# A change to a kernel

A Trainium2 kernel in raw Bass. Each change is traced through the code before it is run; then its result is given, and at the end why.

## The inputs

From the reference program:

~~~python
D_MODEL = 1024
BATCH = 1
SEQ = 512
DEPTH = 2
DEC_BATCH = 8
DEC_SEQ = 8
PAST_LEN = 1024
PAGE_SIZE = 128
HEAD_DIM = 64
GLA_HEADS = D_MODEL // 256
GLA_DV = 64
GLA_DK = 32
GLA_RANK = 16
GLA_TAU = 16.0
HGRN_HEADS = D_MODEL // 256
HGRN_DK = 64
HGRN_DV = 64
ATT_HEADS = D_MODEL // 128
DILATED_GROUPS = ((128, 1), (512, 4), (2048, 16))
WINDOW_MAX = 2048
ROT_DIM = HEAD_DIM // 4
ROPE_THETA = 500000.0
CHUNK = 64
D_FF = 2816
N_EXPERTS = 8
TOP_K = 2
D_FF_EXPERT = 1408
EPS = 1e-6
MIX_WIDTH = GLA_HEADS * GLA_DV + HGRN_HEADS * HGRN_DV + ATT_HEADS * HEAD_DIM
IN_SPLITS = (
    GLA_HEADS * GLA_DK,
    GLA_HEADS * GLA_DK,
    GLA_HEADS * GLA_DV,
    GLA_RANK,
    GLA_HEADS * GLA_DV,
    HGRN_HEADS * HGRN_DK,
    HGRN_HEADS * HGRN_DK,
    HGRN_HEADS * HGRN_DV,
    HGRN_HEADS * HGRN_DV,
    ATT_HEADS * HEAD_DIM,
    ATT_HEADS * HEAD_DIM,
    ATT_HEADS * HEAD_DIM,
)
N_IN = sum(IN_SPLITS)
N_DENSE = (DEPTH + 1) // 2
N_MOE = DEPTH // 2
~~~

The reference program's inputs, by name, type and shape:

~~~text
x_prompt: float32 [1, 512, 1024]
x_sample: float32 [8, 8, 1024]
state_gla: float32 [2, 8, 4, 32, 64]
state_hgrn: float32 [2, 8, 4, 64, 64]
cache_k_win: float32 [2, 8, 1024, 8, 64]
cache_v_win: float32 [2, 8, 1024, 8, 64]
norm_mix_g: float32 [2, 1024]
w_in: float32 [2, 1024, 3344]
gla_w_gate_up: float32 [2, 16, 128]
gla_b_gate: float32 [2, 128]
gla_norm_g: float32 [2, 64]
hgrn_lb_logits: float32 [2, 256]
hgrn_norm_g: float32 [2, 64]
attn_q_norm_g: float32 [2, 64]
attn_k_norm_g: float32 [2, 64]
w_out: float32 [2, 1024, 1024]
norm_ffn_g: float32 [2, 1024]
ffn_w_gate: float32 [1, 1024, 2816]
ffn_w_up: float32 [1, 1024, 2816]
ffn_w_down: float32 [1, 2816, 1024]
moe_w_router: float32 [1, 1024, 8]
moe_w_gate: float32 [1, 8, 1024, 1408]
moe_w_up: float32 [1, 8, 1024, 1408]
moe_w_down: float32 [1, 8, 1408, 1024]
~~~

## The kernel

This version passes the check below. Parts that the changes do not touch are left out, as marked.

~~~python
from contextlib import ExitStack
import numpy as np
import concourse.bass as bass
from concourse import mybir
F32 = mybir.dt.float32
F32R = mybir.dt.float32r
U32 = mybir.dt.uint32
ALU = mybir.AluOpType
ACT = mybir.ActivationFunctionType
AX = mybir.AxisListType
P = 128
D_MODEL, SEQ, DEPTH, NB, DEC, PAST = 1024, 512, 2, 8, 8, 1024
NS = NB * DEC
T = SEQ + NS
HALF = T // 2
KC = D_MODEL // P
TT = SEQ // P
EPS = 1e-6
HEADS_A = HEADS_B = 4
DK_A, DK_B, DV, DH = 32, 64, 64, 64
# ... lines 21 to 23 left out
FE = 11
EXPERTS = (2, 8)
# ... lines 26 to 28 left out
R = 6
SLOT = FE * P
# ... lines 31 to 48 left out
NFEAT = sum(HAS_W)
NV = 8
U_IN = NV + NFEAT
U_OUT = KC
U_EXP = 2 * FE + KC
RING0 = [0, U_IN + U_OUT + EXPERTS[0] * U_EXP]
NVU = NV - 2
UD0 = [0, NVU + U_OUT + EXPERTS[0] * U_EXP]
UD_ITEMS = UD0[1] + NVU + U_OUT
# ... lines 58 to 64 left out
N_ROW = 1 + SUB
ITEM_AT = {x: n for n, x in enumerate(ITEMS)}
CAP = 160
N_EXP = 8
# ... lines 69 to 86 stand in the diff
          ("mask8", NS), ("ident", P), ("bones", P),
          ("rot", P), ("reset", T), ("maskb", NB), ("riota", 8), ("before", P), ("slots", MAX_ITEMS), ("tokens", TT + 1), ("heads4", 4), ("heads2", 2),
          ("to_row", P + BLK - 1), ("of_row16", P), ("of_row8", NS)]
COFF, _o = {}, 0
# ... lines 91 to 160 left out
    return np.ascontiguousarray(np.concatenate([c[n].astype(np.float32) for n, _ in CONSTS], 1))
def build(nc, d):
    ctx = ExitStack()
    with ctx:
        def sb(name, cols):
            return ctx.enter_context(nc.sbuf_tensor(name, [P, cols], F32))
        def sem(name):
            return ctx.enter_context(nc.semaphore(name))
        def tiles(ap, n):
            return ap.rearrange("p (n t) -> p n t", n=n)
        X = tiles(sb("residual", KC * T), KC)
        ring = tiles(sb("weight_ring", R * SLOT), R)
        C = sb("constants", NCONST)
        const = {n: C[:, o:o + w] for n, (o, w) in COFF.items()}
# ... lines 175 to 178 left out
        item_tab = ctx.enter_context(nc.sbuf_tensor("item_table", [1, MAX_ITEMS + 2], mybir.dt.int32))
        N_LIN, N_SCR = 13 * T, 12736
        N_PROJ = 7 * T
        with ExitStack() as over:
            over.enter_context(nc.sbuf_tensor("below_proj_1", [P, (TT + 1) * D_MODEL + N_LIN], F32))
            Ph = tiles(over.enter_context(nc.sbuf_tensor("proj_in_hi", [P, KC * T], F32R)), KC)
            over.enter_context(nc.sbuf_tensor("below_proj_2", [P, 8 * T + N_PROJ], F32))
            Pl = tiles(over.enter_context(nc.sbuf_tensor("proj_in_lo", [P, KC * T], F32R)), KC)
            Uh, Ul = (tiles(over.enter_context(nc.sbuf_tensor(n, [P, 2 * 1024], F32R)), 2) for n in ("proj_weights_hi", "proj_weights_lo"))
        with ExitStack() as over:
            Hh, Hl = (tiles(over.enter_context(nc.sbuf_tensor(n, [P, KC * T], F32R)), KC) for n in ("ffn_in_hi", "ffn_in_lo"))
# ... lines 190 to 195 stand in the diff
        G = tiles(LIN[:, 9 * T:13 * T], 4)
        H = tiles(sb("normed_or_mixed", KC * T), KC)
        mix = H
        qk_ = sb("attn_qk", 8 * T)
        QK = tiles(qk_, 8)
        SCR = sb("scratch", N_SCR)
# ... lines 202 to 204 left out
        def carve(base, *sizes):
            out, o = [], 0
            for s in sizes:
                out.append(base[:, o:o + s])
                o += s
            return out
# ... lines 211 to 255 left out
        N_STEP = TT * (AH // 2)
        PTs = tiles(pt_, 2)
        Os = LIN[:, 7168:7168 + P]
        Qs = LIN[:, 6144:7168].rearrange("p (b h q) -> p b h q", b=NB, h=4)
# ... lines 260 to 278 stand in the diff
        xd = nc.dram_tensor("normed_rows", (T + CAP, D_MODEL), F32, kind="Internal").ap()
        tab = nc.dram_tensor("slot_table", ((MAX_ITEMS + 1) * CAP, 2), U32, kind="Internal").ap()
        ps = ctx.enter_context(nc.psum_tensor("ps", [P, 8, 512], F32))
        def pair(k):
# ... lines 283 to 285 left out
        router_in = sem("router_in")
        x_in, c_in, rest_in, w_land = [sem(f"x_in{i}") for i in range(4)], sem("vectors_in"), sem("consts_in"), [sem(f"weights_in{i}") for i in range(R)]
        s0_in = [sem("gla_state_in"), sem("hgrn_state_in")]
        piece_in = [sem(f"cache_piece_in{i}") for i in range(NPC)]
        stored_s, shifted = sem("states_out"), sem("caches_shifted")
        stored_kv = sem("new_kv_out")
        lb_exp, lb_ready, eps_ready, kt_zero = (sem(n) for n in ("lb_exp", "lb_ready", "eps_ready", "kt_zeroed"))
        sq_ready, sq_used, rinv_ready, h_ready = (sem(n) for n in ("sq_ready", "sq_used", "rinv_ready", "h_ready"))
        h_odd = sem("odd_h_lo_ready")
        v_ready, v_half = sem("v_ready"), sem("v_product")
        unit_done, pe_job, act_job, dve_job = (sem(n) for n in ("unit_done", "pe_job", "act_job", "dve_job"))
        out_evac = sem("out_evac")
        dch, ach = sem("dve_chain"), sem("act_chain")
        lf_abs, lf_ready = sem("lf_abs"), sem("logf_ready")
# ... lines 300 to 304 left out
        e_ready, at_done, ats_done = (sem(n) for n in (
            "in_block_rows", "in_block_spread", "in_block_spread_samples"))
        upd_done, s_ready, vbd_ready, vbd_used, supd_done, sn_ready = (sem(n) for n in (
            "upd_done", "s_ready", "vbd_ready", "vbd_used", "supd_done", "sn_ready"))
        o_done, osq_ready, oss_done, orinv_ready, mixl_ready = (sem(n) for n in (
            "o_done", "osq_ready", "oss_done", "orinv_ready", "mixl_ready"))
        sc_done, sc_free, mx_ready, p_ready, pn_ready, pt_ps, pt_ready, pv_done, mixc_ready = (sem(n) for n in (
            "sc_done", "sc_free", "mx_ready", "p_ready", "pn_ready", "pt_ps", "pt_ready", "pv_done", "mixc_ready"))
        qs_ready, spv_half, os_ready, os_turned = (sem(n) for n in ("qs_ready", "spv_half", "sample_out_ready", "sample_out_turned"))
        ssc_done, ssc_free, smx_ready, sp_ready, spt_ps, spt_ready, spv_done, smix_ready = (sem(n) for n in (
            "ssc_done", "ssc_free", "smx_ready", "sp_ready", "spt_ps", "spt_ready", "spv_done", "smix_ready"))
        sig_ready = sem("sig_ready")
        pf_ready, phi_ready, uhi_ready, u_split = (sem(n) for n in (
            "proj_float_ready", "proj_hi_ready", "proj_weights_hi_ready", "proj_weights_split"))
        hf_ready, hhi_ready, whi_ready, w_split, prod_ready, hidhi_ready, hidlo_ready = (sem(n) for n in (
            "h_float_ready", "h_hi_ready", "weights_hi_ready", "weights_split", "hidden_float", "hidden_hi", "hidden_lo"))
        xtok_ps, xtok_ready, htok_ps, htok_ready, rexp, rexp_done, chosen, ranked, coded, items_ready = (
            sem(n) for n in ("xtok_ps", "xtok_ready", "htok_ps", "htok_ready", "gate_diff", "gate_exp", "chosen", "ranked",
                             "coded", "items_ready"))
        lt_done, lt_ready, rl_done = sem("logits_by_expert"), sem("logits_by_expert_copied"), sem("logits_done")
        spare_in, xd_in, tab_in = sem("spare_rows_in"), sem("normed_rows_out"), sem("slot_table_filled")
# ... lines 326 to 334 stand in the diff
        def pf_ffn(L):
            return PF0[L] + U_OUT
        released = []
        for L in range(DEPTH):
            for half in range(2):
# ... lines 340 to 346 stand in the diff
            n = piece_order.index((b, part))
            return L * len(piece_order) + n, n % NPC
        last_piece, piece_count = {}, {}
        uses, user = [0] * NPC, [None] * NPC
        for L in range(DEPTH):
            for b, part in piece_order:
                m, slot = cache_piece(L, b, part)
# ... lines 354 to 357 left out
        def piece_landed(eng, L, b, part):
            m, slot = cache_piece(L, b, part)
            eng.wait_ge(piece_in[slot], 16 * piece_count[m])
            return pieces[slot]
        Y_FIRST = 16 * (TT + 1 + 1)
# ... lines 363 to 366 left out
        def _(sp):
# ... lines 368 to 386 left out
            for L in range(DEPTH):
# ... lines 388 to 405 left out
                for u in range(U_OUT):
# ... lines 407 to 410 left out
                    if u == R - 1:
# ... lines 412 to 417 left out
                        for at, (b, part) in enumerate(piece_order):
# ... lines 419 to 422 left out
                            m, slot = cache_piece(L, b, part)
                            if at >= NPC:
                                _, bb, pp = last_piece[m]
                                sp.wait_ge((ssc_done, ssc_done, spv_half, spv_done)[pp], L * NB + bb + 1)
                            if part < 2:
                                sp.dma_start(tiles(pieces[slot], 2), d["kcache"][L, b][:, 2 * part:2 * part + 2]).then_inc(piece_in[slot], 16)
                            else:
                                k = 4 * (part - 2)
                                sp.dma_start(tiles(pieces[slot], 4), d["vcache"][L, b][:, k:k + 4]).then_inc(piece_in[slot], 16)
# ... lines 432 to 434 left out
                with sp.Fori(0, EXPERTS[L]) as e:
                    for j in range(U_EXP):
                        s = (base_ring + j) % R
                        sp.wait_ge(unit_done, e * U_EXP + (base_ud + j - R + 1))
                        if j < 2 * FE:
                            src = d["w_gu"][bass.ds(e * (2 * FE) + j, 1)].rearrange("o p c -> (o p) c")
                            sp.dma_start(ring[:, s, 0:1024], src).then_inc(w_land[s], 16)
                            if j % 2 == 0 and j < 20:
                                shift(e * 5 + (3 + j // 4), (j // 2) % 2)
                        else:
                            src = d["w_dn"][bass.ds(e * KC + (j - 2 * FE), 1)].rearrange("o p c -> (o p) c")
# ... lines 446 to 451 stand in the diff
                sp.dma_start(d["y"][tt * P:tt * P + rows], X_tok[0:rows, tt, :]).then_inc(y_first, 16)
            for tt in range(TT + 1):
# ... lines 454 to 473 stand in the diff
        def _(pool):
            pool.wait_ge(rest_in, 16)
            for L in range(DEPTH):
                for c in range(KC):
                    pool.wait_ge(phi_ready, L * KC + c + 1)
                    nc.gpsimd.tensor_tensor(Pl[:, c, :], sq[:, c % 4, :], Ph[:, c, :], ALU.subtract).then_inc(h_ready, 1)
                for u in range(2):
                    pool.wait_ge(*released[RING0[L] + U_IN + u - R])
# ... lines 482 to 572 left out
            def load_slots(rows):
                for st, w in PART:
                    pool.dma_start(got[st][0:w], rows(st * P, w)).then_inc(rows_in, 16)
            def fetch():
                for st, w in PART:
                    nc.gpsimd.indirect_dma_start(XT[st][0:w], None, xd, by_rows(got[st][0:w, 0:1])).then_inc(x_land, 16)
            def add_rows(done):
                for st, w in PART:
                    nc.gpsimd.indirect_dma_start(d["y"], by_rows(put[st][0:w, 0:1]), YT[st][0:w], None,
                                                 compute_op=ALU.add).then_inc(done, 16)
# ... lines 583 to 590 left out
            load_slots(lambda o, w: tab[o:o + w])
            pool.wait_ge(rows_in, 32)
            pool.wait_ge(xd_in, 16 * (TT + 1))
            fetch()
# ... lines 595 to 623 stand in the diff
        @block.scalar
        def _(act):
            chain = [0]
            def link(op):
# ... lines 628 to 630 left out
            def norm(k, buf, out, wait_x, between=lambda c: None):
                for c in range(KC):
# ... lines 633 to 636 left out
                    nc.scalar.activation(buf[:, c % 4, :], X[:, c, :], ACT.Square).then_inc(sq_ready, 1)
                act.wait_ge(sq_used, KC * k + KC)
                link(nc.scalar.activation(split(out), pair(0), ACT.Ln, bias=eps_col, scale=1.0 / D_MODEL))
                nc.scalar.activation(out, out, ACT.Exp, scale=-0.5).then_inc(rinv_ready, 1)
# ... lines 641 to 644 left out
            for L in range(DEPTH):
# ... lines 646 to 663 left out
                for n in range(10):
# ... lines 665 to 668 left out
                    half, tt = n // 5, n % 5
# ... lines 670 to 674 left out
                for n, (kind, i) in enumerate(JOBS):
# ... lines 676 to 686 left out
                    src = pair((n + 1) % 4)
# ... lines 688 to 816 left out
                if L == 0:
# ... lines 818 to 821 left out
                    for e in range(EXPERTS[0]):
# ... lines 823 to 825 left out
                        for j in range(U_EXP):
# ... lines 827 to 829 left out
                            if j < 2 * FE and j % 2 == 0:
                                act.wait_ge(unit_done, e * U_EXP + (ud_ffn(0) + j + 1))
                                if i >= 2:
                                    act.wait_ge(prod_ready, e * FE + (i - 1))
                                nc.scalar.activation(split(ft[:, i % 2, :]), pair(j % 4), ACT.Silu).then_inc(sig_ready, 1)
                            elif j < 2 * FE:
                                act.wait_ge(prod_ready, e * FE + (i + 1))
                                nc.scalar.activation(hidh[:, i, :], ft[:, 2 + i % 2, :], ACT.Copy).then_inc(hidhi_ready, 1)
            for tt in range(TT + 1):
                rows = P if tt < TT else NS
                act.wait_ge(xtok_ps, tt + 1)
                k = 2 + 2 * (tt % 3)
                nc.scalar.activation(X_tok[0:rows, tt, :].rearrange("p (a c) -> p a c", a=2), ps[0:rows, k:k + 2, :],
                                     ACT.Copy).then_inc(xtok_ready, 1)
            act.wait_ge(stored_kv, 2 * 16 * (2 + 2 * NB))
            for tt in range(TT + 1):
                rows = P if tt < TT else NS
                act.wait_ge(htok_ps, tt + 1)
                k = 2 * (tt % 2)
                nc.scalar.activation(H_tok[0:rows, tt, :].rearrange("p (a c) -> p a c", a=2), ps[0:rows, 4 + k:6 + k, :],
# ... lines 850 to 890 stand in the diff
                for a in range(2):
                    op = nc.tensor.matmul(out_pair[:, a, :], w, rhs[:, a * HALF:a * HALF + HALF], start=k == 0, stop=k == kn - 1)
                return op
            def gemm3(out, w, r, k, kn):
                for n, (x, y) in enumerate(((w[0], r[0]), (w[0], r[1]), (w[1], r[0]))):
                    op = nc.tensor.matmul(out, x, y, start=k == 0 and n == 0, stop=k == kn - 1 and n == 2)
                return op
            def landed(n):
                pe.wait_ge(w_land[n % R], 16 * (n // R + 1))
                return ring[:, n % R, :]
            def split_unit(n, kn):
                L = n >= RING0[1]
                u = n - RING0[L]
                pe.wait_ge(u_split, L * U_IN + u + 1)
# ... lines 905 to 913 left out
            for L in range(DEPTH):
# ... lines 915 to 973 left out
                        nc.tensor.transpose(ps[:, 1, c * P:c * P + P], kd[:, c * P:c * P + P], const["ident"])
# ... lines 975 to 977 left out
                    nc.tensor.transpose(ps[0:NS, KDS_BANK[ct], o:o + P], kd[:, SEQ:T], const["ident"]).then_inc(kdt_ps, 1)
# ... lines 979 to 1136 left out
                                op = nc.tensor.transpose(ps[:, 4 + h, kb * P:kb * P + P], Pp[i][:, h, kb * P:kb * P + P], const["ident"])
# ... lines 1138 to 1148 left out
                            nc.tensor.transpose(ps[:, 3 + c // 4, (c % 4) * P:(c % 4) * P + P], Ps[:, q, c:PAST:8], const["ident"])
                        nc.tensor.transpose(ps[0:NS, 5, 0:P], Ps[:, q, PAST:PAST + NS], const["ident"]).then_inc(spt_ps, 1)
                    if b >= 2:
                        pe.wait_ge(os_ready, NB * L + b - 1)
                        nc.tensor.transpose(ps[:, 6 + b % 2, 0:P], Os, const["ident"]).then_inc(os_turned, 1)
# ... lines 1154 to 1200 left out
                def ffn_products(j, k, kn, w):
                    src = (Hh, Hl) if j < 2 * FE else (hidh, hidl)
# ... lines 1203 to 1264 left out
                op = nc.tensor.transpose(ps[0:rows, 2, tt * 8:tt * 8 + 8], LT[:, tt * P:tt * P + rows], const["ident"][0:8, 0:8])
# ... lines 1266 to 1270 left out
            nc.tensor.matmul(ps[:, 0, 0:40], const["before"], M, start=True, stop=True, skip_group_check=True)
            for t2 in range(TT + 1):
                n = TT + 1 - t2
                op = nc.tensor.matmul(ps[:, 0, t2 * 8 + 8:48].rearrange("p (n e) -> p n e", e=8), const["ones"],
                                      M[:, t2 * 8:t2 * 8 + 8].rearrange("p (o e) -> p o e", o=1).to_broadcast([P, n, 8]),
                                      start=False, stop=True, skip_group_check=True)
            op.then_inc(ranked, 1)
# ... lines 1278 to 1328 stand in the diff
            n_chain = [0]
            def link(op):
                op.then_inc(dch, 1)
                n_chain[0] += 1
# ... lines 1333 to 1338 left out
            v.tensor_tensor(LB[:, 26:28], l1, LB[:, 28:30], ALU.subtract).then_inc(lb_ready, 1)
# ... lines 1340 to 1355 left out
            for L in range(DEPTH):
# ... lines 1357 to 1371 left out
                for n, (kind, i) in enumerate(JOBS):
# ... lines 1373 to 1384 left out
                    src = pair((n + 1) % 4)
# ... lines 1386 to 1643 left out
            lg, eq, first, second, both, code = t3(0), t3(40), t3(95), t3(135), t3(176), t3(216)
# ... lines 1645 to 1689 left out
            of_item = RW[0:1, 320 + MAX_ITEMS * 8:320 + MAX_ITEMS * 9]
            link(v.tensor_reduce(of_item, tab, AX.X, ALU.add))
            link(v.tensor_scalar(of_item, of_item, float(N_EXP - 1), None, ALU.min))
            v.tensor_copy(item_tab[0:1, 0:MAX_ITEMS], of_item)
# ... lines 1694 to 1708 stand in the diff
        k, n = w.shape
        return f(w.reshape(k // P, P, n // P, P).transpose(2, 1, 0, 3).reshape(n // P, P, k))
    out = {"consts": shape_constants()}
    no_slots = np.zeros(((MAX_ITEMS + 1) * CAP, 2), np.uint32)
# ... lines 1713 to 1731 left out
    out["w_out"] = np.stack([unit(i["w_out"][L]) for L in range(DEPTH)])
    half = FE * P
    gates, ups, downs = [], [], []
    for h in range(2):
# ... lines 1736 to 1745 stand in the diff
    out["lb_logits"] = f(i["hgrn_lb_logits"].reshape(DEPTH, 2, P).transpose(2, 0, 1).reshape(P, 4))
    cols = []
    for L in range(DEPTH):
        cols += [i["norm_mix_g"][L].reshape(KC, P).T, i["norm_ffn_g"][L].reshape(KC, P).T, i["gla_b_gate"][L].reshape(P, 1)]
# ... lines 1750 to 1786 left out
~~~

## The check

Each version is built for the chip and then run in the instruction-level simulator with its race detector on. The run must end, and the outputs must be finite and agree with the reference within bounds. A version can fail by a data race, a semaphore race, a deadlock, NaN or inf, wrong values, a read of memory that it has not written, or a refusal by the build. The simulator fills memory that was never written with NaN and refuses most reads of bytes that still belong to an earlier tile. The race detector takes semaphore waits and drains, with what follows from them, as order. Queue order serves between TensorE's matmuls and transposes, except in the row-tile case below; on another engine it does not order a compute instruction's write after an earlier compute instruction's read, whatever the distance. It also counts as data races, when nothing orders them, two engines on one PSUM bank and 32-partition quadrant, reads included; two matmuls from different row tiles of one tiling mode into one bank and quadrant; and two Pool instructions in which different Q7 cores both read or both write the same 16 partitions, the cores being counted from each operand's start partition. A wait on an engine's compute instruction covers its earlier compute instructions. Most reads of SBUF or PSUM bytes last written under another tensor's name are refused, padding included.

## Change 1, to the kernel above

~~~diff
--- before.py
+++ after.py
@@ -69,18 +69,19 @@
 PER_EXP = -(-T // CAP)
 MAX_ITEMS = N_EXP + 2 * T // CAP
 CAP2 = CAP - P
-UNITS = []
-for _f in range(FE + 1):
-    if _f < FE:
-        UNITS += [("gate", _f), ("up", _f)]
-    if _f >= 1:
-        UNITS.append(("down", _f - 1))
-U_ITEM = len(UNITS)
+CH = FE * P // 4
+HID = 2 * CH
+TURNED = (range(0, HID // P), range(HID // P, FE))
+U_FIRST = 2 * KC + len(TURNED[0])
+U_BODY = 2 * KC + FE
+NR = 9
+NW = 3
+assert U_BODY % NR == 0 and U_FIRST % NW == 0 and (U_BODY - U_FIRST) % R == 0
+UNIT_WIDTH = [4 * CH] * KC + [D_MODEL] * len(TURNED[1]) + [4 * CH] * KC + [D_MODEL] * len(TURNED[0])
+FIRST_WIDTH = UNIT_WIDTH[0:KC] + UNIT_WIDTH[KC + len(TURNED[1]):]
 NSPLIT = 3
 AHEAD = 2
 assert U_EXP % NSPLIT == 0
-UNIT_AT = {u: n for n, u in enumerate(UNITS)}
-SLOT_USES = [len(range(s, U_ITEM, R)) for s in range(R)]
 CT = 3
 CT_HEADS = (4, 2, 2)
 CONSTS = [("ones", P), ("lnc", SEQ), ("smask", PAST), ("smask_new", NB * NS), ("cos", T), ("sin", T), ("mask16", P),
@@ -190,6 +191,12 @@
             hidh, hidl = (tiles(over.enter_context(nc.sbuf_tensor(n, [P, FE * T], F32R)), FE) for n in ("hidden_hi", "hidden_lo"))
             ft = tiles(over.enter_context(nc.sbuf_tensor("ffn_temps", [P, 4 * T], F32)), 4)
             Wh, Wl = (tiles(over.enter_context(nc.sbuf_tensor(n, [P, NSPLIT * SLOT], F32R)), NSPLIT) for n in ("weights_hi", "weights_lo"))
+        with ExitStack() as over:
+            over.enter_context(nc.sbuf_tensor("below_expert_1", [P, (TT + 1) * D_MODEL + N_LIN + KC * T + 64], F32))
+            HTh, HTl = (tiles(over.enter_context(nc.sbuf_tensor(n, [P, FE * P], F32R)), FE) for n in ("hidden_turned_hi", "hidden_turned_lo"))
+            over.enter_context(nc.sbuf_tensor("below_expert_2", [P, 8 * T - 64 - 2 * FE * P], F32))
+            EWh, EWl = (tiles(over.enter_context(nc.sbuf_tensor(n, [P, NW * SLOT], F32R)), NW) for n in ("expert_weights_hi", "expert_weights_lo"))
+            Xh, Xl = (tiles(over.enter_context(nc.sbuf_tensor(n, [P, KC * P], F32R)), KC) for n in ("item_in_hi", "item_in_lo"))
         V = tiles(sb("values", (TT + 1) * D_MODEL), TT + 1)
         LIN = sb("linear", N_LIN)
         Q, K, B = (tiles(LIN[:, i * 3 * T:(i + 1) * 3 * T], 3) for i in range(3))
@@ -260,19 +267,26 @@
         sqf = tiles(LIN[:, 4096:4096 + 4 * T], 4)
         rinv_f = LIN[:, 4096 + 4 * T:4096 + 5 * T]
         H_tok = V
-        xg_, hidg_, tg_, yt_ = carve(SCR, KC * CAP, FE * CAP, 2 * CAP, KC * CAP)
-        Xg, hidg, tg, Yt = tiles(xg_, KC), tiles(hidg_, FE), tiles(tg_, 2), tiles(yt_, KC)
+        x_few = tiles(SCR[:, 2 * NW * SLOT + 2 * KC * P:2 * NW * SLOT + 2 * KC * P + KC * CAP2], KC)
+        ht_few = tiles(qk_[:, 64 + 2 * FE * P:64 + 2 * FE * P + FE * CAP2], FE)
+        FEW_AT = HID // P * CAP2 + CAP2
+        hid_rows = [LIN[0:w, n * FE * P:(n + 1) * FE * P] for n, w in enumerate((P, CAP - P))]
+        gate_a, gate_b, gate_few = carve(LIN[:, 2 * FE * P:2 * FE * P + 3 * CH], CH, CH, CH)
         X_tok = tiles(LIN[:, 0:(TT + 1) * D_MODEL], TT + 1)
         XT = [H_tok[:, st, :] for st in range(2)]
         RW = LIN[:, 5120:5120 + 512]
         WRT = LIN[:, 7040:7104]
         LT = LIN[0:8, 5696:5696 + T]
         h_ = H.rearrange("p a t -> p (a t)")
+        x_ = X.rearrange("p a t -> p (a t)")
+        first_slot = (RING0[1] + U_IN + U_OUT) % R
+        by_use = [ring[:, (first_slot + q) % R, :] for q in range(R)] + [x_[:, q * SLOT:q * SLOT + SLOT] for q in range(NR - R)]
+        slots = [by_use[(q + U_FIRST) % NR] for q in range(NR)]
         YT = [h_[:, st * D_MODEL:(st + 1) * D_MODEL] for st in range(2)]
         slot_of = qk_[:, 0:16].bitcast(U32)
         pick_f = qk_[:, 16:16 + 4 * (TT + 1)].rearrange("p (r t c) -> p r t c", r=2, c=2)
         pick_u = qk_[:, 16:16 + 4 * (TT + 1)].bitcast(U32).rearrange("p (r t c) -> p r t c", r=2, c=2)
-        got = [qk_[:, 40 + 2 * st:42 + 2 * st].bitcast(U32) for st in range(2)]
+        got, kept = ([qk_[:, o + 2 * st:o + 2 + 2 * st].bitcast(U32) for st in range(2)] for o in (40, 48))
         put = [qk_[:, 44 + 2 * st:46 + 2 * st].bitcast(U32) for st in range(2)]
         slot_w = [qk_[:, 45 + 2 * st:46 + 2 * st] for st in range(2)]
         PART = ((0, P), (1, CAP2))
@@ -326,9 +340,13 @@
         y_first, y_added, last_added = sem("residual_rows_out"), sem("item_rows_added"), sem("last_item_rows_added")
         pool_at = sem("pool_program_at")
         rows_in, x_land, put_ready = sem("item_slots_in"), sem("item_rows_in"), sem("item_slots_kept")
-        silu_ready, hid_ready, yt_ready, ytok_ps, ytok_ready = (sem(n) for n in (
-            "silu_ready", "hid_ready", "yt_ready", "ytok_ps", "ytok_ready"))
-        xg_ps, xg_ready = sem("item_rows_turned"), sem("item_in_ready")
+        ew_in = [sem(f"expert_unit_in{q}") for q in range(NR)]
+        ew_hi, ew_split = sem("expert_unit_hi"), sem("expert_unit_split")
+        silu_ready, hid_ready, ht_ps, ht_hi, ht_ready = (sem(n) for n in (
+            "gates_ready", "hidden_rows_ready", "hidden_in_psum", "hidden_rounded", "hidden_split"))
+        xg_ps, xg_hi, xg_ready = sem("item_rows_turned"), sem("item_rounded"), sem("item_split")
+        xg_few, hid_few = sem("item_few_rows_copied"), sem("hidden_few_rows_copied")
+        ytok_ready = sem("item_out_rows")
         block = ctx.enter_context(nc.Block())
         def ud_ffn(L):
             return UD0[L] + NVU + U_OUT
@@ -340,7 +358,17 @@
                 released += [(unit_done, UD0[L] + 3 * half + u + 1) for u in range(3)] + [(v_half, 10 * L + 5 * half + 5)]
             released += [(pe_job, L * NJ + n + 1) for n in range(NJ) if HAS_W[n]]
             released += [(unit_done, UD0[L] + NVU + u + 1) for u in range(U_OUT + (EXPERTS[0] * U_EXP if L == 0 else 0))]
-        landings = [len(range(s, len(released), R)) for s in range(R)]
+        def item_unit(before, j):
+            return j if before is None else before * U_BODY + (U_FIRST + j)
+        def unit_slot(before, j):
+            return (j + NR - U_FIRST % NR if before is None else j) % NR
+        def unit_landed(eng, before, j):
+            q = unit_slot(before, j)
+            if before is None:
+                eng.wait_ge(ew_in[q], 16 * ((j + NR - U_FIRST % NR) // NR + (q >= NR - U_FIRST % NR)))
+            else:
+                eng.wait_ge(ew_in[q], before * (16 * U_BODY // NR) + 16 * ((U_FIRST + NR - U_FIRST % NR) // NR + j // NR + (q >= NR - U_FIRST % NR)))
+            return slots[q]
         piece_order = [(b - (part >= 2), part) for b in range(NB + 1) for part in range(4)
                        if 0 <= b - (part >= 2) < NB]
         def cache_piece(L, b, part):
@@ -446,6 +474,26 @@
                             sp.dma_start(ring[:, s, :], src).then_inc(w_land[s], 16)
             sp.wait_ge(unit_done, UD0[1] + NVU + 1)
             sp.dma_start(WRT, d["w_router"]).then_inc(router_in, 16)
+            def load_unit(before, j, kind, src):
+                n = item_unit(before, j)
+                if before is None and j < R:
+                    sp.wait_ge(unit_done, UD_ITEMS - R + j + 1)
+                elif before is None and j < NR:
+                    sp.wait_ge(xtok_ps, TT + 1)
+                    sp.wait_ge(h_ready, 4 * KC)
+                else:
+                    sp.wait_ge(unit_done, n + (UD_ITEMS - (NR - 1)))
+                w = 4 * CH if kind == "gu" else D_MODEL
+                q = unit_slot(before, j)
+                sp.dma_start(slots[q][:, 0:w], src.rearrange("o p c -> (o p) c")).then_inc(ew_in[q], 16)
+            def gate_up_rows(before, j0, x, half):
+                for k in range(KC):
+                    load_unit(before, j0 + k, "gu", d["w_gu_moe"][bass.ds(x * (2 * KC) + (half * KC + k), 1)])
+            def down_rows(before, j0, x, half):
+                for m, f in enumerate(TURNED[half]):
+                    load_unit(before, j0 + m, "dn", d["w_dn_moe"][bass.ds(x * FE + f, 1)])
+            for k in range(R):
+                load_unit(None, k, "gu", d["w_gu_moe"][k:k + 1])
             for tt in range(TT + 1):
                 rows = P if tt < TT else NS
                 sp.wait_ge(xtok_ready, tt + 1)
@@ -454,20 +502,24 @@
                 rows = P if tt < TT else NS
                 sp.wait_ge(htok_ready, tt + 1)
                 sp.dma_start(xd[tt * P:tt * P + rows], H_tok[0:rows, tt, :]).then_inc(xd_in, 16)
-            sp.wait_ge(unit_done, UD_ITEMS)
+            for k in range(R, KC):
+                load_unit(None, k, "gu", d["w_gu_moe"][k:k + 1])
+            for k in range(KC):
+                load_unit(None, KC + k, "gu", d["w_gu_moe"][KC + k:KC + k + 1])
+            for m, f in enumerate(TURNED[0]):
+                load_unit(None, 2 * KC + m, "dn", d["w_dn_moe"][f:f + 1])
             sp.wait_ge(items_ready, 1)
-            n_items = sp.value_load(item_tab[0:1, MAX_ITEMS:MAX_ITEMS + 1], min_val=N_EXP, max_val=MAX_ITEMS)
-            with sp.Fori(0, n_items) as i:
-                x = sp.value_load(item_tab[0:1, bass.ds(i, 1)], min_val=0, max_val=N_EXP - 1)
-                for j, (kind, f) in enumerate(UNITS):
-                    s = j % R
-                    last = j - R if j >= R else max(range(s, U_ITEM, R)) - U_ITEM
-                    sp.wait_ge(unit_done, i * U_ITEM + (UD_ITEMS + last + 1))
-                    if kind == "down":
-                        src = d["w_dn_moe"][bass.ds(x * FE + f, 1)]
-                    else:
-                        src = d["w_gu"][bass.ds(x * (2 * FE) + (EXPERTS[0] * 2 * FE + 2 * f + (kind == "up")), 1)]
-                    sp.dma_start(ring[:, s, 0:1024], src.rearrange("o p c -> (o p) c")).then_inc(w_land[s], 16)
+            last_item = sp.value_load(item_tab[0:1, MAX_ITEMS + 1:MAX_ITEMS + 2], min_val=N_EXP - 1, max_val=MAX_ITEMS - 1)
+            with sp.Fori(0, last_item) as before:
+                xp = sp.value_load(item_tab[0:1, bass.ds(before, 1)], min_val=0, max_val=N_EXP - 1)
+                x = sp.value_load(item_tab[0:1, bass.ds(before + 1, 1)], min_val=0, max_val=N_EXP - 1)
+                gate_up_rows(before, 0, x, 0)
+                down_rows(before, KC, xp, 1)
+                gate_up_rows(before, KC + len(TURNED[1]), x, 1)
+                down_rows(before, 2 * KC + len(TURNED[1]), x, 0)
+            for m, f in enumerate(TURNED[1]):
+                g = (N_EXP - 1) * FE + f
+                load_unit(last_item, m, "dn", d["w_dn_moe"][g:g + 1])
             sp.wait_ge(shifted, 16 * 2 * DEPTH * NB)
             sp.wait_ge(last_added, 32)
         @block.gpsimd
@@ -595,29 +647,33 @@
             pool.wait_ge(y_first, Y_FIRST)
             pool.wait_ge(items_ready, 1)
             last_item = pool.value_load(item_tab[0:1, MAX_ITEMS + 1:MAX_ITEMS + 2], min_val=N_EXP - 1, max_val=MAX_ITEMS - 1)
-            def item(i, before):
+            def keep_slots(i, before):
+                pool.sem_inc(pool_at, 1)
                 if before is not None:
-                    pool.wait_ge(x_land, i * 32 + 32)
-                    pool.wait_ge(ytok_ready, i)
-                    pool.sem_inc(pool_at, 1)
-                    add_rows(y_added)
-                    pool.wait_ge(y_added, before * 32 + 32)
-                    pool.sem_inc(pool_at, 1)
-                else:
-                    pool.wait_ge(x_land, 32)
+                    for st, w in PART:
+                        nc.gpsimd.tensor_copy(put[st][0:w], kept[st][0:w])
                 for st, w in PART:
-                    op = nc.gpsimd.tensor_copy(put[st][0:w], got[st][0:w])
+                    op = nc.gpsimd.tensor_copy(kept[st][0:w], got[st][0:w])
                 op.then_inc(put_ready, 1)
                 pool.wait_ge(put_ready, i + 1)
+            def item(i, before):
+                pool.wait_ge(x_land, i * 32 + 32)
+                keep_slots(i, before)
                 load_slots(lambda o, w: tab[bass.ds(i * CAP + (CAP + o), w)])
                 pool.wait_ge(rows_in, i * 32 + 64)
                 pool.wait_ge(xg_ps, i + 1)
                 pool.sem_inc(pool_at, 1)
                 fetch()
+                if before is not None:
+                    pool.wait_ge(ytok_ready, i)
+                    pool.sem_inc(pool_at, 1)
+                    add_rows(y_added)
+                    pool.wait_ge(y_added, before * 32 + 32)
             item(0, None)
             with pool.Fori(0, last_item) as before:
                 item(before + 1, before)
             pool.wait_ge(x_land, last_item * 32 + 64)
+            keep_slots(last_item + 1, last_item)
             pool.wait_ge(ytok_ready, last_item + 1)
             pool.sem_inc(pool_at, 1)
             add_rows(last_added)
@@ -850,41 +906,67 @@
                                      ACT.Copy).then_inc(htok_ready, 1)
             act.wait_ge(rexp, 1)
             nc.scalar.activation(RW[:, 80:85], RW[:, 80:85], ACT.Exp).then_inc(rexp_done, 1)
-            def copy_xg(count):
+            def round_unit(before, j, w):
+                slot = unit_landed(act, before, j)
+                if not (before is None and j < NW):
+                    act.wait_ge(unit_done, item_unit(before, j) + (UD_ITEMS - NW + 1))
+                nc.scalar.activation(EWh[:, j % NW, 0:w], slot[:, 0:w], ACT.Copy).then_inc(ew_hi, 1)
+            for j in range(NW):
+                round_unit(None, j, FIRST_WIDTH[j])
+            def copy_in(count):
                 act.wait_ge(xg_ps, count)
-                for k in range(0, KC, 3):
-                    m = min(3, KC - k)
-                    op = nc.scalar.activation(Xg[:, k:k + m, :], ps[:, 5 + k // 3, 0:m * CAP].rearrange("p (k s) -> p k s", k=m), ACT.Copy)
-                op.then_inc(xg_ready, 1)
-            def copy_tok(count):
-                act.wait_ge(ytok_ps, count)
-                act.wait_ge(put_ready, count)
-                for (st, w), bank in zip(PART, (5, 0)):
-                    op = nc.scalar.activation(YT[st][0:w].rearrange("p (a c) -> p a c", a=2), ps[0:w, bank:bank + 2, :], ACT.Copy,
-                                              scale=slot_w[st][0:w])
+                for b in range(2):
+                    nc.scalar.activation(Xh[:, 4 * b:4 * b + 4, :], tiles(ps[:, 3 + b, :], 4), ACT.Copy).then_inc(xg_hi, 1)
+                nc.scalar.activation(x_few, tiles(ps[:, 2, FEW_AT:FEW_AT + KC * CAP2], KC), ACT.Copy).then_inc(xg_few, 1)
+            def copy_out(count):
+                act.wait_ge(put_ready, count + 1)
+                nc.scalar.activation(YT[0].rearrange("p (a c) -> p a c", a=2), ps[:, 5:7, :], ACT.Copy, scale=slot_w[0])
+                for c in range(4):
+                    r = slice(32 * c, 32 * c + 32)
+                    op = nc.scalar.activation(YT[1][0:CAP2, 256 * c:256 * c + 256], ps[r, 7, 0:256], ACT.Copy, scale=slot_w[1][0:CAP2])
                 op.then_inc(ytok_ready, 1)
-            def item(i, before):
-                for f in range(FE):
-                    act.wait_ge(unit_done, i * U_ITEM + (UD_ITEMS + UNIT_AT[("up", f)] + 1))
-                    if f >= 2:
-                        act.wait_ge(hid_ready, i * FE + (f - 1))
-                    nc.scalar.activation(tg[:, f % 2, :], ps[:, 3 + f % 2, 0:CAP], ACT.Silu).then_inc(silu_ready, 1)
-                    if f == 0 and before is not None:
-                        copy_tok(i)
-                act.wait_ge(unit_done, i * U_ITEM + (UD_ITEMS + UNIT_AT[("up", FE - 1)] + 1))
-                copy_xg(i + 2)
-                act.wait_ge(unit_done, i * U_ITEM + (UD_ITEMS + U_ITEM))
-                for k in range(0, KC, 3):
-                    m = min(3, KC - k)
-                    op = nc.scalar.activation(Yt[:, k:k + m, :], ps[:, k // 3, 0:m * CAP].rearrange("p (k s) -> p k s", k=m), ACT.Copy)
-                op.then_inc(yt_ready, 1)
-            copy_xg(1)
+            def gates(before, j):
+                act.wait_ge(unit_done, item_unit(before, j) + (UD_ITEMS + 1))
+                nc.scalar.activation(gate_a, ps[:, 0, 0:CH], ACT.Silu).then_inc(silu_ready, 1)
+                nc.scalar.activation(gate_b, ps[:, 1, 0:CH], ACT.Silu).then_inc(silu_ready, 1)
+                nc.scalar.activation(gate_few[0:DH], ps[0:DH, 4, 0:CH], ACT.Silu).then_inc(silu_ready, 1)
+            def copy_hidden(step, half):
+                act.wait_ge(ht_ps, step + 1)
+                for b in range(2):
+                    f = TURNED[half][4 * b:4 * b + 4]
+                    nc.scalar.activation(HTh[:, f[0]:f[-1] + 1, :], tiles(ps[:, b, 0:len(f) * P], len(f)), ACT.Copy).then_inc(ht_hi, 1)
+                f = TURNED[half]
+                nc.scalar.activation(ht_few[:, f[0]:f[-1] + 1, :], tiles(ps[:, 2, 0:len(f) * CAP2], len(f)), ACT.Copy).then_inc(hid_few, 1)
+            def item(before):
+                first = before is None
+                i = 0 if first else before + 1
+                n_units, n_prev = (U_FIRST, 0) if first else (U_BODY, len(TURNED[1]))
+                gated = (KC - 1, 2 * KC + n_prev - 1)
+                turned = (KC - 1 if first else KC + 1, 2 * KC + n_prev + 1)
+                for j in range(n_units):
+                    if j in gated:
+                        gates(before, j)
+                    w = (FIRST_WIDTH if first else UNIT_WIDTH) + UNIT_WIDTH
+                    round_unit(before, j + NW, w[j + NW])
+                    if j in turned:
+                        half = turned.index(j)
+                        copy_hidden(i * 2 + half, half)
+                        if half:
+                            copy_in(i + 2)
+                    if j == KC + n_prev - 1 and not first:
+                        copy_out(i)
+            copy_in(1)
+            act.wait_ge(y_first, Y_FIRST)
             act.wait_ge(items_ready, 1)
             last_item = act.value_load(item_tab[0:1, MAX_ITEMS + 1:MAX_ITEMS + 2], min_val=N_EXP - 1, max_val=MAX_ITEMS - 1)
-            item(0, None)
+            item(None)
             with act.Fori(0, last_item) as before:
-                item(before + 1, before)
-            copy_tok(last_item + 1)
+                item(before)
+            for m in range(len(TURNED[1])):
+                if m + NW < len(TURNED[1]):
+                    round_unit(last_item, m + NW, D_MODEL)
+            act.wait_ge(unit_done, item_unit(last_item, len(TURNED[1]) - 1) + (UD_ITEMS + 1))
+            copy_out(last_item + 1)
         @block.tensor
         def _(pe):
             def gemm(out_pair, w, rhs, k, kn):
@@ -1278,51 +1360,76 @@
             def gather(count):
                 pe.wait_ge(x_land, count * 32)
                 for k in range(KC):
-                    o = (k % 3) * CAP
-                    nc.tensor.transpose(ps[:, 5 + k // 3, o:o + P], XT[0][:, k * P:k * P + P], const["ident"])
+                    nc.tensor.transpose(ps[:, 3 + k // 4, k % 4 * P:k % 4 * P + P], XT[0][:, k * P:k * P + P], const["ident"])
                 for k in range(KC):
-                    o = (k % 3) * CAP
-                    op = nc.tensor.transpose(ps[:, 5 + k // 3, o + P:o + CAP], XT[1][0:CAP2, k * P:k * P + P], const["ident"][0:CAP2, 0:CAP2])
+                    o = FEW_AT + k * CAP2
+                    op = nc.tensor.transpose(ps[:, 2, o:o + CAP2], XT[1][0:CAP2, k * P:k * P + P], const["ident"][0:CAP2, 0:CAP2])
                 op.then_inc(xg_ps, 1)
-            def transpose_out(count):
-                pe.wait_ge(yt_ready, count)
+            PASSES = ((0, 0), (0, 1), (1, 0))
+            def rows_by_weights(before, j, x, few, outs, few_out, first, last):
+                pe.wait_ge(ew_split, item_unit(before, j) + 1)
+                w, whole = [t[:, j % NW, :] for t in (EWh, EWl)], slots[unit_slot(before, j)]
+                c = few_out.shape[-1]
+                for o, out in outs:
+                    for n, (a, b) in enumerate(PASSES):
+                        nc.tensor.matmul(out, x[a], w[b][:, o:o + out.shape[-1]], start=first and n == 0, stop=last and n == 2)
+                for m in range(4):
+                    op = nc.tensor.matmul(few_out[32 * m:32 * m + 32], few, whole[:, m * c:m * c + c], start=first, stop=last)
+                op.then_inc(unit_done, 1)
+            def gate_up(before, j0):
                 for k in range(KC):
-                    nc.tensor.transpose(ps[:, 5 + k // 4, (k % 4) * P:(k % 4) * P + P], Yt[:, k, 0:P], const["ident"])
-                for k in range(KC):
-                    op = nc.tensor.transpose(ps[0:CAP2, k // 4, (k % 4) * P:(k % 4) * P + P], Yt[:, k, P:CAP], const["ident"])
-                op.then_inc(ytok_ps, 1)
-            def item(i, before):
-                pe.wait_ge(xg_ready, i + 1)
-                for j, (kind, f) in enumerate(UNITS):
-                    s = j % R
-                    if kind == "down" and f == 0 and before is not None:
-                        pe.wait_ge(ytok_ready, i)
-                    if (kind, f) == ("down", KC):
+                    rows_by_weights(before, j0 + k, [x[:, k, :] for x in (Xh, Xl)], x_few[:, k, :],
+                                    [(c * CH, ps[:, c, 0:CH]) for c in range(4)], ps[:, 4, 0:CH], k == 0, k == KC - 1)
+            def down(before, j, f):
+                rows_by_weights(before, j, [x[:, f, :] for x in (HTh, HTl)], ht_few[:, f, :],
+                                [(512 * n, ps[:, 5 + n, :]) for n in range(2)], ps[:, 7, 0:256], f == 0, f == FE - 1)
+            def turn_hidden(step, half):
+                pe.wait_ge(hid_ready, step + 1)
+                for k, f in enumerate(TURNED[half]):
+                    nc.tensor.transpose(ps[:, k // 4, k % 4 * P:k % 4 * P + P], hid_rows[0][:, f * P:f * P + P], const["ident"])
+                for k, f in enumerate(TURNED[half]):
+                    op = nc.tensor.transpose(ps[:, 2, k * CAP2:k * CAP2 + CAP2], hid_rows[1][:, f * P:f * P + P], const["ident"][0:CAP2, 0:CAP2])
+                op.then_inc(ht_ps, 1)
+            def item(before):
+                first = before is None
+                i = 0 if first else before + 1
+                pe.wait_ge(xg_ready, i * 2 + 2)
+                pe.wait_ge(xg_few, i + 1)
+                if not first:
+                    pe.wait_ge(ht_ready, before * 4 + 4)
+                    pe.wait_ge(hid_few, before * 2 + 2)
+                gate_up(before, 0)
+                j = KC
+                if not first:
+                    for m, f in enumerate(TURNED[1]):
+                        if m == 2:
+                            turn_hidden(i * 2, 0)
+                        down(before, j + m, f)
+                    j += len(TURNED[1])
+                else:
+                    turn_hidden(0, 0)
+                pe.wait_ge(ht_ready, i * 4 + 2)
+                pe.wait_ge(hid_few, i * 2 + 1)
+                gate_up(before, j)
+                j += KC
+                if not first:
+                    pe.wait_ge(ytok_ready, i)
+                for m, f in enumerate(TURNED[0]):
+                    if m == 2:
+                        turn_hidden(i * 2 + 1, 1)
                         gather(i + 2)
-                    pe.wait_ge(w_land[s], i * (16 * SLOT_USES[s]) + 16 * (landings[s] + j // R + 1))
-                    w = ring[:, s, 0:1024].rearrange("p (k c) -> p k c", k=KC)
-                    if kind != "down":
-                        if f >= 2:
-                            pe.wait_ge(hid_ready, i * FE + (f - 1))
-                        o = CAP * (kind == "up")
-                        for k in range(KC):
-                            op = nc.tensor.matmul(ps[:, 3 + f % 2, o:o + CAP], w[:, k, :], Xg[:, k, :], start=k == 0, stop=k == KC - 1)
-                    else:
-                        pe.wait_ge(hid_ready, i * FE + (f + 1))
-                        for k in range(KC):
-                            op = nc.tensor.matmul(ps[:, k // 3, (k % 3) * CAP:(k % 3) * CAP + CAP], w[:, k, :], hidg[:, f, :],
-                                                  start=f == 0 and k % 3 == 0, stop=f == FE - 1, skip_group_check=True)
-                    op.then_inc(unit_done, 1)
-                    if (kind, f) == ("up", 0) and before is not None:
-                        transpose_out(i)
+                    down(before, j + m, f)
             idle_products(100, 1)
             gather(1)
             pe.wait_ge(items_ready, 1)
             last_item = pe.value_load(item_tab[0:1, MAX_ITEMS + 1:MAX_ITEMS + 2], min_val=N_EXP - 1, max_val=MAX_ITEMS - 1)
-            item(0, None)
+            item(None)
             with pe.Fori(0, last_item) as before:
-                item(before + 1, before)
-            transpose_out(last_item + 1)
+                item(before)
+            pe.wait_ge(ht_ready, last_item * 4 + 4)
+            pe.wait_ge(hid_few, last_item * 2 + 2)
+            for m, f in enumerate(TURNED[1]):
+                down(last_item, m, f)
         @block.vector
         def _(dve):
             v = nc.vector
@@ -1694,15 +1801,60 @@
             v.tensor_copy(item_tab[0:1, MAX_ITEMS:MAX_ITEMS + 1], upto[0:1, 7:8])
             v.tensor_scalar(item_tab[0:1, MAX_ITEMS + 1:MAX_ITEMS + 2], upto[0:1, 7:8], -1.0, None, ALU.add).then_inc(items_ready, 1)
             dve.wait_ge(coded, 1)
+            for j in range(NW):
+                q = unit_slot(None, j)
+                dve.wait_ge(ew_hi, j + 1)
+                v.tensor_tensor(EWl[:, j, :], slots[q], EWh[:, j, :], ALU.subtract).then_inc(ew_split, 1)
             dve.wait_ge(items_ready, 1)
             last_item = dve.value_load(item_tab[0:1, MAX_ITEMS + 1:MAX_ITEMS + 2], min_val=N_EXP - 1, max_val=MAX_ITEMS - 1)
-            def item(i):
-                for f in range(FE):
-                    dve.wait_ge(silu_ready, i * FE + (f + 1))
-                    v.tensor_tensor(hidg[:, f, :], tg[:, f % 2, :], ps[:, 3 + f % 2, CAP:2 * CAP], ALU.mult).then_inc(hid_ready, 1)
-            item(0)
+            def remainder(before, j, w):
+                q = unit_slot(before, j)
+                dve.wait_ge(ew_hi, item_unit(before, j) + 1)
+                v.tensor_tensor(EWl[:, j % NW, 0:w], slots[q][:, 0:w], EWh[:, j % NW, 0:w], ALU.subtract).then_inc(ew_split, 1)
+            def hidden(step, half):
+                o = half * HID
+                few = hid_rows[1]
+                dve.wait_ge(silu_ready, step * 3 + 1)
+                v.tensor_tensor(hid_rows[0][:, o:o + CH], ps[:, 2, 0:CH], gate_a, ALU.mult)
+                dve.wait_ge(silu_ready, step * 3 + 2)
+                v.tensor_tensor(hid_rows[0][:, o + CH:o + HID], ps[:, 3, 0:CH], gate_b, ALU.mult)
+                dve.wait_ge(silu_ready, step * 3 + 3)
+                v.tensor_tensor(few[:, o:o + CH], ps[64:96, 4, 0:CH], gate_few[0:32], ALU.mult)
+                v.tensor_tensor(few[:, o + CH:o + HID], ps[96:128, 4, 0:CH], gate_few[32:64], ALU.mult).then_inc(hid_ready, 1)
+            def hidden_remainder(step, half):
+                for b in range(2):
+                    f = TURNED[half][4 * b:4 * b + 4]
+                    dve.wait_ge(ht_hi, step * 2 + b + 1)
+                    v.tensor_tensor(HTl[:, f[0]:f[-1] + 1, :], tiles(ps[:, b, 0:len(f) * P], len(f)), HTh[:, f[0]:f[-1] + 1, :],
+                                    ALU.subtract).then_inc(ht_ready, 1)
+            def in_remainder(count):
+                for b in range(2):
+                    dve.wait_ge(xg_hi, count * 2 + b - 1)
+                    v.tensor_tensor(Xl[:, 4 * b:4 * b + 4, :], tiles(ps[:, 3 + b, :], 4), Xh[:, 4 * b:4 * b + 4, :],
+                                    ALU.subtract).then_inc(xg_ready, 1)
+            def item(before):
+                first = before is None
+                i = 0 if first else before + 1
+                n_units, n_prev = (U_FIRST, 0) if first else (U_BODY, len(TURNED[1]))
+                gated = (KC - 1, 2 * KC + n_prev - 1)
+                turned = (KC - 1 if first else KC + 1, 2 * KC + n_prev + 1)
+                for j in range(n_units):
+                    if j in gated:
+                        hidden(i * 2 + gated.index(j), gated.index(j))
+                    w = (FIRST_WIDTH if first else UNIT_WIDTH) + UNIT_WIDTH
+                    remainder(before, j + NW, w[j + NW])
+                    if j in turned:
+                        half = turned.index(j)
+                        hidden_remainder(i * 2 + half, half)
+                        if half:
+                            in_remainder(i + 2)
+            in_remainder(1)
+            item(None)
             with dve.Fori(0, last_item) as before:
-                item(before + 1)
+                item(before)
+            for m in range(len(TURNED[1])):
+                if m + NW < len(TURNED[1]):
+                    remainder(last_item, m + NW, D_MODEL)
 def lay_inputs(i):
     f = np.ascontiguousarray
     def unit(w):
@@ -1736,10 +1888,10 @@
         gates.append(i["ffn_w_gate"][0][:, h * half:(h + 1) * half])
         ups.append(i["ffn_w_up"][0][:, h * half:(h + 1) * half])
         downs.append(i["ffn_w_down"][0][h * half:(h + 1) * half])
-    gates += list(i["moe_w_gate"][0])
-    ups += list(i["moe_w_up"][0])
     out["w_gu"] = np.concatenate([np.stack([unit(g), unit(u)], 1).reshape(2 * FE, P, D_MODEL) for g, u in zip(gates, ups)], 0)
     out["w_dn"] = np.concatenate([unit(w) for w in downs], 0)
+    moe = np.stack([i["moe_w_gate"][0].reshape(N_EXP, KC, P, 2, HID), i["moe_w_up"][0].reshape(N_EXP, KC, P, 2, HID)], 4)
+    out["w_gu_moe"] = f(moe.transpose(0, 3, 1, 2, 4, 5).reshape(N_EXP * 2 * KC, P, 2 * HID))
     out["w_dn_moe"] = f(i["moe_w_down"][0].reshape(N_EXP * FE, P, D_MODEL))
     out["w_router"] = f(i["moe_w_router"][0].reshape(KC, P, 8).transpose(1, 0, 2).reshape(P, 64))
     out["w_up"] = f(i["gla_w_gate_up"].transpose(1, 0, 2).reshape(RANK, DEPTH * P))
~~~

### Trace

1. The diff in order.
   - Constants: CH=352, HID=704, TURNED=(0..4, 5..10), U_FIRST=21, U_BODY=27, NR=9, NW=3.
   - Overlays: HTh/HTl over `qk_`; EWh/EWl/Xh/Xl over `SCR`.
   - Views: x_few, ht_few, hid_rows, gates, `slots` (ring plus residual), `kept`.
   - Semaphores: ew_in[9], ew_hi, ew_split, ht_*, xg_hi, xg_few, hid_few.
   - Helpers `item_unit`, `unit_slot`, `unit_landed`.
   - SP: unit loads and the item loop.
   - Pool: `keep_slots` and a later `add_rows`.
   - ScalarE: rounding, gates, copies from banks 0 to 7.
   - TensorE: `rows_by_weights`, `turn_hidden`, `gather` into banks 3, 4 and 2.
   - VectorE: remainders and hidden products.
   - Host: `w_gu_moe`.

2. Do the overlays line up? V+LIN+H+64 reaches `qk_` column 64. HTh is 64..1472 and HTl 1472..2880; `below_expert_2` takes 4608-64-2816=1728, ending at `SCR`. EWh is 0..4224, EWl 4224..8448, Xh 8448..9472, Xl 9472..10496 and x_few 10496..10752, inside 12736. ht_few starts at 2880, past HTl. `kept` at 48..51 clears `put` at 44..47 and the overlay at 64. Each view is written and read under one name.

3. Slot arithmetic. `slots[q]` is by_use[(q+3)%9], and first unit j has q=(j+6)%9, hence by_use[j%9]. Units 0 to 5 sit in the ring and wait for `UD_ITEMS - R + j + 1`. Units 6 to 8 lie in the residual behind `xtok_ps` and `h_ready`, whose total of 32 rests on left-out lines. Unit n≥9 waits for UD_ITEMS+n-8, which is completion of n-9.

4. Landing counts. First: j=0 gives q=6, count 1; j=12 gives q=0, 18//9=2 (units 3, 12). Body, before=0: j=0 is unit 21, third use of q=0, formula 3. j=6 is unit 27, fourth use of q=6, formula 3+0+1. Looking ahead, j=27 gives 3+3=6, equal to the next trip's 48/16+3. All agree.

5. EWh/EWl reuse: unit n waits for UD_ITEMS+n-2, completion of n-3; 21 and 27 are multiples of 3, so `j % NW` is continuous. In the last body trip widths 1408 are used for tail down units of 1024 columns. The extra columns hold bytes of an older landed load: finite, and not used by the down products.

6. Weights layout: the transpose gives rows (expert, half, k, p) with gate 704 then up 704. Chunks 0,1 are gate and 2,3 up, matching `gates` (banks 0,1, partitions 0..63 of bank 4) and `hidden` (banks 2,3, partitions 64..127 of bank 4). The few-row VectorE product has one PSUM and one SBUF input, a legal pair. Each column tile's start clears only its own quadrant of bank 4, as the Trainium skill's PSUM page gives for a zero region.

7. Does `turn_hidden` overwrite gate banks still being read? It waits for `hid_ready`, set by VectorE after the third `silu_ready`, so ScalarE reads of 0, 1, 4 and VectorE reads of 2, 3, 4 are finished. For step 0 the next `gate_up` waits for `ht_ready` and `hid_few`. Closed for that half.

8. The second half, first item (i=0). TensorE at m=2 runs `turn_hidden(i * 2 + 1, 1)` and then `gather(i + 2)`. The turn ends with `ps[:, 2, k * CAP2:...]` for k=0..5, columns 0..191 of bank 2, and `ht_ps` becomes 2. `gather(2)` has one wait, `pe.wait_ge(x_land, count * 32)`, that is 64. It writes banks 3 and 4, then `ps[:, 2, o:o + CAP2]` with o=FEW_AT+32k, columns 192..447 of bank 2, on all 128 partitions.

9. What does ScalarE do meanwhile? At j=17 `copy_hidden(1, 1)` passes `ht_ps` ≥ 2, reads banks 0 and 1, then reads `ps[:, 2, 0:len(f) * CAP2]`, columns 0..191 of bank 2 in all quadrants, and increments `hid_few` to 2. Is there a TensorE wait on that before the gather writes? TensorE's `hid_few` wait of `before * 2 + 2` stands at the next item's start, after this gather. The earlier one, `i * 2 + 1`, is met by step 0's copy.

10. Could `x_land` carry the order? The second fetch follows `xg_ps` ≥ 1, `rows_in` and `put_ready`. None depends on ScalarE's step 1 copy; the Pool wait on `ytok_ready` comes after the fetch. So the read and the transposes are unordered. Disjoint columns do not help: the Trainium skill's PSUM page says different engines on one bank and quadrant collide even at disjoint columns, and the check counts it. This holds in every item.

11. Banks 3 and 4 in that gather: VectorE's reads ended before `hid_ready`, and `copy_in` waits for `xg_ps`. Bank 2's later read by `copy_in` is after `xg_ps` and is ordered. Next `gate_up` waits for `xg_ready`, `xg_few`, `ht_ready` and `hid_few`.

12. Pool `keep_slots` from the second item on: `tensor_copy(put[st], kept[st])` reads `kept`, then `tensor_copy(kept[st], got[st])` writes it with no wait between. The check does not let Pool queue order cover a compute instruction's write after an earlier compute instruction's read, so this is a second unordered pair. `put` itself is rewritten only after `y_added`.

13. Output: `copy_out(i)` needs `put_ready` i+1, supplied by `keep_slots(i)` before the Pool waits for `ytok_ready`. No cycle: fetch precedes that wait, and TensorE reaches down units 0..5 without Pool's add. Down start is f=0, stop f=10, with banks 5 to 7 untouched between. The tail's six units match six loads.

14. Weighing. Counts, widths and waits otherwise agree, and no hang or wrong index appears. The bank 2 access of `gather` against the few-row read in `copy_hidden` is unordered from the first item, and the `kept` overwrite follows in the second. Both are data races; the bank conflict is expected first.

Verdict before the run: it fails with a data race (chance of passing: 4 in 100).

### Result

The version failed with a data race.

~~~text
RaceCondition: Single-core race (core 0)
WRITE(attn_qk) without proper synchronization with prior op READ(attn_qk) which is Pool instruction #256, but this WRITE is only synchronized with Pool instructions through #251.
Prior Instruction I-1605 :  PL TensorCopy out=[dt.uint32@attn_qk_set+44:[[4608, 128], [1, 2]]] in=[dt.uint32@attn_qk_set+48:[[4608, 128], [1, 2]]] 
Current Instruction I-1607 :  PL TensorCopy out=[dt.uint32@attn_qk_set+48:[[4608, 128], [1, 2]]] in=[dt.uint32@attn_qk_set+40:[[4608, 128], [1, 2]]] 
~~~

## Trying a fix

Step 12 names this fault: I-1605 reads `kept` at column 48 into `put` at 44, and I-1607 writes 48 from `got` at 40, synchronized only through #251, not #256. A wait between is needed. Step 10's bank 2 pair is mended too.

~~~diff
--- before.py
+++ after.py
@@ -652,9 +652,11 @@
                 if before is not None:
                     for st, w in PART:
-                        nc.gpsimd.tensor_copy(put[st][0:w], kept[st][0:w])
+                        op = nc.gpsimd.tensor_copy(put[st][0:w], kept[st][0:w])
+                    op.then_inc(put_ready, 1)
+                    pool.wait_ge(put_ready, i * 2)
                 for st, w in PART:
                     op = nc.gpsimd.tensor_copy(kept[st][0:w], got[st][0:w])
                 op.then_inc(put_ready, 1)
-                pool.wait_ge(put_ready, i + 1)
+                pool.wait_ge(put_ready, i * 2 + 1)
             def item(i, before):
                 pool.wait_ge(x_land, i * 32 + 32)
@@ -920,5 +922,5 @@
                 nc.scalar.activation(x_few, tiles(ps[:, 2, FEW_AT:FEW_AT + KC * CAP2], KC), ACT.Copy).then_inc(xg_few, 1)
             def copy_out(count):
-                act.wait_ge(put_ready, count + 1)
+                act.wait_ge(put_ready, count * 2 + 1)
                 nc.scalar.activation(YT[0].rearrange("p (a c) -> p a c", a=2), ps[:, 5:7, :], ACT.Copy, scale=slot_w[0])
                 for c in range(4):
@@ -1418,4 +1420,5 @@
                     if m == 2:
                         turn_hidden(i * 2 + 1, 1)
+                        pe.wait_ge(hid_few, i * 2 + 2)
                         gather(i + 2)
                     down(before, j + m, f)
~~~

The first call leaves `put_ready` at 1; call i raises it to 2i after the `put` copies and to 2i+1 after the `kept` copies, so both waits and `copy_out` agree. Before `gather`, ScalarE needs only down unit m=1 finished and `ht_ps`, both already supplied by TensorE, so `hid_few` cannot block. The remaining risk is a later race that the early stop hid, or wrong values resting on left-out lines. Chance of passing: 77 in 100.

The patched version passed the check.

The run confirms that the patched version passes, though it was not run on a chip. The `put_ready` edits cure the reported pair. No run tested the `hid_few` line alone. It gives up overlap by holding `gather`'s writes to banks 3 and 4 too; a wait before its second loop would do. The forecast's "ScalarE needs only down unit m=1 finished and `ht_ps`" is false: `round_unit` also waits for unit j+3 to land.

## Why change 1 failed

The deciding rule is the check's: queue order on an engine other than TensorE does not order a compute instruction's write after an earlier compute instruction's read. Before the change there was no `kept`: `put` was copied straight from `got`, after the `y_added` wait for the previous item. `keep_slots(0, None)` skips the first pair of copies, so the fault begins at `keep_slots(1, 0)`.

On a chip this pair is likely harmless. Both operands start at partition 0, so one Q7 core handles a given partition in both copies, and the Trainium skill's GPSIMD page says a core starts the next instruction once its share of the last is finished. Its warning concerns partitions written by a different core. This was not run on a chip.

The trace in hindsight. Step 12 reached the reported pair and the deciding rule. Step 14 is false where it says "the bank conflict is expected first" and that the `kept` overwrite "follows in the second". Pool's `item(0, None)` has no `ytok_ready` wait, so `keep_slots(1, 0)` needs only `x_land` 64 and Pool's earlier waits. `gather(2)` needs the same 64 but stands after both `gate_up` calls and two down units of TensorE's first item.

The bank 2 conflict of steps 8 to 10 stands in the changed code, but no run reported it. By the PSUM page it could harm a chip, whenever the two accesses overlap in time. The patched version orders it with the `hid_few` wait before `gather`. Step 3 rested on left-out lines for the `h_ready` total of 32.

To carry over. When a change makes an engine other than TensorE write bytes that an earlier instruction of the same engine reads, look for a wait or a drain between the two that covers the read. To rank two races, compare how far each engine runs ahead, not the item number.
